# Start-up of the fused decoder step: constant-ready signalling, first input and weight loads, tensor-engine and activation-table warm-up

A Trainium2 kernel in raw Bass, reviewed for correctness before it was run.

## The reference

~~~python
import functools
import jax, jax.numpy as jnp
from jax import lax
import numpy as np
D_MODEL = 1024
BATCH = 1
SEQ = 256
DEPTH = 2
DEC_BATCH = 8
DEC_SEQ = 1
PAST_LEN = 2048
PAGE_SIZE = 128
HEAD_DIM = 64
D_A = 3 * D_MODEL // 8
D_B = D_MODEL // 4
D_C = D_MODEL - D_A - D_B
N_HEADS_B = D_B // HEAD_DIM
CONV_A = 3
CONV_C = 31
CHUNK = 128
D_IN = 3 * D_A + 2 * D_B + 2 * D_C
D_PLE = 256
D_FF = 11 * D_MODEL // 4
N_EXPERTS = 8
TOP_K = 2
D_EXPERT = 2 * D_MODEL
N_DENSE = (DEPTH + 1) // 2
N_MOE = DEPTH // 2
EPS = 1e-6
kernel_name = 'hybrid_conv_chunkmlp_conformer_decoder_step'
def rmsnorm(x, g):
    xf = x.astype(jnp.float32)
    y = xf * lax.rsqrt(jnp.mean(xf * xf, axis=-1, keepdims=True) + EPS)
    return (y * g.astype(jnp.float32)).astype(x.dtype)
def layernorm(x, g, b):
    xf = x.astype(jnp.float32)
    mu = jnp.mean(xf, axis=-1, keepdims=True)
    xc = xf - mu
    var = jnp.mean(xc * xc, axis=-1, keepdims=True)
    y = xc * lax.rsqrt(var + EPS) * g.astype(jnp.float32) + b.astype(jnp.float32)
    return y.astype(x.dtype)
def causal_dwconv(x, prev, w):
    xp = jnp.concatenate([prev.astype(x.dtype), x], axis=1)
    y = lax.conv_general_dilated(
        xp, w[:, None, :].astype(x.dtype), window_strides=(1,), padding='VALID',
        dimension_numbers=('NWC', 'WIO', 'NWC'), feature_group_count=x.shape[-1])
    return y, xp[:, -(w.shape[0] - 1):]
def chunk_mix(v, w_s, b_s):
    n, length, _ = v.shape
    n_chunks = -(-length // CHUNK)
    pad = n_chunks * CHUNK - length
    vp = jnp.pad(v, ((0, 0), (0, pad), (0, 0))).reshape(n, n_chunks, CHUNK, N_HEADS_B, HEAD_DIM)
    mask = jnp.tril(jnp.ones((CHUNK, CHUNK), dtype=bool))
    wm = jnp.where(mask[None], w_s, jnp.zeros_like(w_s)).astype(v.dtype)
    s = jnp.einsum('hts,ncshd->ncthd', wm, vp) + b_s.T[None, None, :, :, None].astype(v.dtype)
    return s.reshape(n, n_chunks * CHUNK, D_B)[:, :length]
def swiglu(x, w_gate, w_up, w_down):
    return (jax.nn.silu(x @ w_gate) * (x @ w_up)) @ w_down
def moe_swiglu(x, w_router, w_gate, w_up, w_down):
    logits = (x @ w_router).astype(jnp.float32)
    top_v, top_i = lax.top_k(logits, TOP_K)
    top_w = jax.nn.softmax(top_v, axis=-1)
    gates = jnp.einsum('...k,...ke->...e', top_w,
                       jax.nn.one_hot(top_i, N_EXPERTS, dtype=jnp.float32)).astype(x.dtype)
    out = jnp.zeros_like(x)
    for e in range(N_EXPERTS):
        out = out + gates[..., e:e + 1] * swiglu(x, w_gate[e], w_up[e], w_down[e])
    return out
def hybrid_layer(h, p_i, prev_a, prev_c, g_mix, w_in, w_conv_a, w_s, b_s, g_ln_b, b_ln_b,
                 w_conv_c, b_conv_c, g_ln_c, b_ln_c, g_out, w_o, g_ffn, ffn,
                 g_ple, w_ple_gate, w_ple_proj):
    n = rmsnorm(h, g_mix)
    z = n @ w_in
    o1, o2, o3 = D_A, 2 * D_A, 3 * D_A
    o4 = o3 + 2 * D_B
    gate_b, gate_c, xa = z[..., :o1], z[..., o1:o2], z[..., o2:o3]
    conv_a, new_a = causal_dwconv(gate_c * xa, prev_a, w_conv_a)
    y_a = gate_b * conv_a
    zb = jax.nn.gelu(z[..., o3:o4])
    u = zb[..., :D_B]
    v = layernorm(zb[..., D_B:], g_ln_b, b_ln_b)
    y_b = u * chunk_mix(v, w_s, b_s)
    zc = z[..., o4:]
    glu = zc[..., :D_C] * jax.nn.sigmoid(zc[..., D_C:])
    conv_c, new_c = causal_dwconv(glu, prev_c, w_conv_c)
    y_c = jax.nn.silu(layernorm(conv_c + b_conv_c, g_ln_c, b_ln_c))
    y = jnp.concatenate([rmsnorm(y_a, g_out[:D_A]),
                         rmsnorm(y_b, g_out[D_A:D_A + D_B]),
                         rmsnorm(y_c, g_out[D_A + D_B:])], axis=-1)
    h = h + y @ w_o
    h = h + ffn(rmsnorm(h, g_ffn))
    h = h + jax.nn.sigmoid(rmsnorm(h, g_ple) @ w_ple_gate) * (p_i @ w_ple_proj)
    return h, new_a, new_c, v
def setup_inputs(seed: int = 0) -> dict:
    key = jax.random.key(seed)
    ks = iter(jax.random.split(key, 40))
    f32 = jnp.float32
    def nrm(shape, scale):
        return jax.random.normal(next(ks), shape, f32) * scale
    def gain(shape):
        return 1.0 + nrm(shape, 0.05)
    return {
        'x_prompt': nrm((BATCH, SEQ, D_MODEL), 1.0),
        'x_sample': nrm((DEC_BATCH, DEC_SEQ, D_MODEL), 1.0),
        'state_conv_a': nrm((DEPTH, DEC_BATCH, CONV_A - 1, D_A), 1.0),
        'state_conv_c': nrm((DEPTH, DEC_BATCH, CONV_C - 1, D_C), 1.0),
        'p_prompt': nrm((DEPTH, BATCH, SEQ, D_PLE), 1.0),
        'p_sample': nrm((DEPTH, DEC_BATCH, DEC_SEQ, D_PLE), 1.0),
        'g_mix': gain((DEPTH, D_MODEL)),
        'w_in': nrm((DEPTH, D_MODEL, D_IN), D_MODEL ** -0.5),
        'w_conv_a': nrm((DEPTH, CONV_A, D_A), CONV_A ** -0.5),
        'w_s': nrm((DEPTH, N_HEADS_B, CHUNK, CHUNK), CHUNK ** -0.5),
        'b_s': 1.0 + nrm((DEPTH, N_HEADS_B, CHUNK), 0.1),
        'g_ln_b': gain((DEPTH, D_B)),
        'b_ln_b': nrm((DEPTH, D_B), 0.02),
        'w_conv_c': nrm((DEPTH, CONV_C, D_C), CONV_C ** -0.5),
        'b_conv_c': nrm((DEPTH, D_C), 0.02),
        'g_ln_c': gain((DEPTH, D_C)),
        'b_ln_c': nrm((DEPTH, D_C), 0.02),
        'g_out': gain((DEPTH, D_MODEL)),
        'w_o': nrm((DEPTH, D_MODEL, D_MODEL), D_MODEL ** -0.5),
        'g_ffn': gain((DEPTH, D_MODEL)),
        'w_ff_gate': nrm((N_DENSE, D_MODEL, D_FF), D_MODEL ** -0.5),
        'w_ff_up': nrm((N_DENSE, D_MODEL, D_FF), D_MODEL ** -0.5),
        'w_ff_down': nrm((N_DENSE, D_FF, D_MODEL), D_FF ** -0.5),
        'w_router': nrm((N_MOE, D_MODEL, N_EXPERTS), D_MODEL ** -0.5),
        'w_ex_gate': nrm((N_MOE, N_EXPERTS, D_MODEL, D_EXPERT), D_MODEL ** -0.5),
        'w_ex_up': nrm((N_MOE, N_EXPERTS, D_MODEL, D_EXPERT), D_MODEL ** -0.5),
        'w_ex_down': nrm((N_MOE, N_EXPERTS, D_EXPERT, D_MODEL), D_EXPERT ** -0.5),
        'g_ple': gain((DEPTH, D_MODEL)),
        'w_ple_gate': nrm((DEPTH, D_MODEL, D_MODEL), D_MODEL ** -0.5),
        'w_ple_proj': nrm((DEPTH, D_PLE, D_MODEL), D_PLE ** -0.5),
        'g_final': gain((D_MODEL,)),
    }
def reference(x_prompt, x_sample, state_conv_a, state_conv_c, p_prompt, p_sample,
              g_mix, w_in, w_conv_a, w_s, b_s, g_ln_b, b_ln_b, w_conv_c, b_conv_c,
              g_ln_c, b_ln_c, g_out, w_o, g_ffn, w_ff_gate, w_ff_up, w_ff_down,
              w_router, w_ex_gate, w_ex_up, w_ex_down, g_ple, w_ple_gate, w_ple_proj,
              g_final):
    hp, hs = x_prompt, x_sample
    na_p, na_s, nc_p, nc_s, nv_s = [], [], [], [], []
    for i in range(DEPTH):
        j = i // 2
        if i % 2 == 0:
            ffn = functools.partial(swiglu, w_gate=w_ff_gate[j], w_up=w_ff_up[j],
                                    w_down=w_ff_down[j])
        else:
            ffn = functools.partial(moe_swiglu, w_router=w_router[j], w_gate=w_ex_gate[j],
                                    w_up=w_ex_up[j], w_down=w_ex_down[j])
        def run(h, p_i, prev_a, prev_c):
            return hybrid_layer(h, p_i, prev_a, prev_c, g_mix[i], w_in[i], w_conv_a[i],
                                w_s[i], b_s[i], g_ln_b[i], b_ln_b[i], w_conv_c[i],
                                b_conv_c[i], g_ln_c[i], b_ln_c[i], g_out[i], w_o[i],
                                g_ffn[i], ffn, g_ple[i], w_ple_gate[i], w_ple_proj[i])
        zeros_a = jnp.zeros((hp.shape[0], CONV_A - 1, D_A), hp.dtype)
        zeros_c = jnp.zeros((hp.shape[0], CONV_C - 1, D_C), hp.dtype)
        hp, a_p, c_p, _ = run(hp, p_prompt[i], zeros_a, zeros_c)
        hs, a_s, c_s, v_s = run(hs, p_sample[i], state_conv_a[i], state_conv_c[i])
        na_p.append(a_p)
        na_s.append(a_s)
        nc_p.append(c_p)
        nc_s.append(c_s)
        nv_s.append(v_s)
    y_prompt = rmsnorm(hp, g_final)
    y_sample = rmsnorm(hs, g_final)
    return (y_prompt, y_sample, jnp.stack(na_p), jnp.stack(na_s), jnp.stack(nc_p),
            jnp.stack(nc_s), jnp.stack(nv_s))
_drawn_inputs = setup_inputs
def setup_inputs(seed=0):
    import zlib
    import numpy as np
    out = dict(_drawn_inputs(seed))
    spreads = {}
    factors = {'b_ln_b': 2.878, 'b_ln_c': 2.879, 'g_ple': 5.619}
    for name, (base, spread) in spreads.items():
        noise = np.random.default_rng([zlib.crc32(name.encode()), seed]).standard_normal(out[name].shape)
        drawn = base * np.exp(spread * noise) if base else spread * noise
        out[name] = __import__('jax').numpy.asarray(drawn.astype(out[name].dtype))
    for name, factor in factors.items():
        out[name] = (out[name] * factor).astype(out[name].dtype)
    return out
~~~

## The kernel before

This version passed the check below.

Parts that the change does not touch are left out, as marked.

~~~python
from contextlib import ExitStack, nullcontext
import concourse.bass as bass
from concourse import mybir
F32 = mybir.dt.float32
F32R = mybir.dt.float32r
I32 = mybir.dt.int32
ALU = mybir.AluOpType
ACT = mybir.ActivationFunctionType
AX_X = mybir.AxisListType.X
P = 128
D_MODEL, SEQ, DEPTH, NB = 1024, 256, 2, 8
HEAD = 64
D_A, D_B = 3 * D_MODEL // 8, D_MODEL // 4
D_C = D_MODEL - D_A - D_B
TAPS_A, TAPS_C = 3, 31
D_PLE, D_FF, N_EXP, D_EXP = 256, 11 * D_MODEL // 4, 8, 2 * D_MODEL
EPS = 1e-6
T = SEQ + NB
KD = D_MODEL // P
CA, CB, CC = D_A // P, D_B // P, D_C // P
NHEAD = D_B // HEAD
CHUNKS = SEQ // P
KF, KE, KP = D_FF // P, D_EXP // P, D_PLE // P
TT = CHUNKS + 1
TOKS = [P] * CHUNKS + [NB]
CAP = 128
ROUNDS = -(-T // CAP)
UNITS = ROUNDS * N_EXP
WBLOCKS = 32
RING = 3
PRE_MOE = (2 * (KD * (3 * CA + 2 * CB + 2 * CC) + KP * KD + KD * KD) + 3 * KF * KD + KD * KD) // WBLOCKS
UNIT_SLOTS = 3 * KE * KD // WBLOCKS
TAIL_SLOTS = KD * KD // WBLOCKS
SLOTS = PRE_MOE + N_EXP * UNIT_SLOTS + TAIL_SLOTS
QBLOCKS = 8
QUARTERS = WBLOCKS // QBLOCKS
SPLITS = 4
AHEAD = SPLITS - 1
UNIT_Q = UNIT_SLOTS * QUARTERS
NG = D_EXP // 512
GROUP_Q = 2 * KD * 4 // QBLOCKS
DOWN_Q0 = NG * GROUP_Q
KH = KF // 2
Y_POOL = 2
ONEHOT_Q = 3
INDEX_Q = 6
INDEXED_Q = 7
ROWS_Q = (28, DOWN_Q0 + 3)
XG_Q = (DOWN_Q0 + 3, DOWN_Q0 + 6)
XG_BANK = (5, 1)
ROW = D_MODEL + 1
LAST = N_EXP - 1
IDS_Q = 1
SPREAD_Q = 8
EARLY_Q = (40, 45)
LAST_BANKS = (2, 4, 3, 5, 6, 7, 0, 1)
assert UNIT_SLOTS % RING == 0 and PRE_MOE % RING == 0 and UNIT_Q % SPLITS == 0 and KF % 2 == 0
PAR = {}
_at = 0
for _name, _n in (("g_mix", KD), ("g_ln_b", CB), ("b_ln_b", CB), ("b_conv_c", CC), ("g_ln_c", CC),
# ... lines 61 to 65 left out
NPAR = _at
NST_A, NST_C = CA * NB * (TAPS_A - 1), CC * NB * (TAPS_C - 1)
N_ZC, N_ZAB = 2 * CC, 3 * CA + 2 * CB
BASE = []
# ... lines 70 to 78 left out
BANKS = 4
_k = {"zc": KD, "zab": KD, "pp": KP, "wo": KD, "ff": KD, "down": KH, "ff2": KD, "down2": KH, "ple": KD}
NEED = []
_t = 0
for _b in BASE:
    _ends = sorted((v, n) for n, v in _b.items())
    for _i, (_v, _n) in enumerate(_ends):
        _stop = _ends[_i + 1][0] if _i + 1 < len(_ends) else _v + KD
        for _c in range(_v, _stop):
            _t += _k[_n]
            NEED.append(-(-_t // QBLOCKS))
DENSE_Q = PRE_MOE * QUARTERS
FP32_Q = [N_ZC + N_ZAB + KP * KD // QBLOCKS + (KD if _l == 0 else 0) for _l in range(DEPTH)]
FP32_FROM = [NEED[_b["zc"]] - 1 for _b in BASE]
def in_fp32(q):
    return any(0 <= q - a < n for a, n in zip(FP32_FROM, FP32_Q))
SPLIT_Q = [q for q in range(DENSE_Q) if not in_fp32(q)]
SPLIT_AT = -len(SPLIT_Q) % SPLITS
# ... lines 97 to 102 left out
def build(nc, wstream, x_in, p_in, par_in, state_in, y_out, a_prompt, a_sample, c_prompt, c_sample, v_sample):
    xn_rows = nc.dram_tensor("xn_rows", [T, ROW], F32, kind="Internal").ap()
    y_rows = nc.dram_tensor("y_rows", [1 + UNITS * CAP, D_MODEL], F32, kind="Internal").ap()
    with ExitStack() as ctx:
        def sb(name, shape, dt=F32):
            return ctx.enter_context(nc.sbuf_tensor(name, shape, dt))
        def sem(name):
            return ctx.enter_context(nc.semaphore(name))
# ... lines 111 to 141 left out
        ident = sb("ident", [P, P])
        eps = sb("eps", [P, 1])
        iota = sb("iota", [P, CAP])
        lt8 = sb("lt8", [P, N_EXP, N_EXP])
# ... lines 146 to 163 left out
        def cut(*shape):
# ... lines 165 to 168 left out
            _s[0] += n
            return v if len(shape) == 1 else v.rearrange(
                "p (a b) -> p a b", b=shape[1]) if len(shape) == 2 else v.rearrange(
                "p (a b c) -> p a b c", b=shape[1], c=shape[2])
        logit = cut(TT, N_EXP)
# ... lines 174 to 189 left out
        most = cut(1)
        warm = cut(2)
        flag = sb("flag", [1, 1], I32)
        slot_tok = sb("slot_tok", [P, 1], I32)
        scales = sb("scales", [P, 2])
        row_scale, out_scale = scales[:, 0:1], scales[:, 1:2]
        slot_gate = sb("slot_gate", [P, 1])
        row_id, late_id = (sb(n, [P, 2, TT], I32) for n in ("row_id", "late_id"))
        assert _s[0] <= 1024
        bank = [ctx.enter_context(nc.psum_tensor(f"bank{i}", [P, 512], F32)) for i in range(8)]
        def col(l, name, i=0):
            o = PAR[name][0] + i
            return par[:, l, o:o + 1]
        def cols(l, name):
            o, n = PAR[name]
            return par[:, l, o:o + n]
        consts = sem("consts_ready")
        loaded = [sem(f"layer_inputs_loaded_{l}") for l in range(DEPTH)]
        par_loaded = [sem(f"parameters_loaded_{l}") for l in range(DEPTH)]
        x_loaded = sem("x_loaded")
        landed = [sem(f"slot_landed_{i}") for i in range(RING)]
        tail_landed = sem("second_tail_slot_landed")
        dense = {n: sem(f"{n}_dense") for n in ("hi", "lo", "used")}
        tail = {n: sem(f"{n}_tail") for n in ("hi", "lo", "used")}
        acc_ready = sem("acc_ready")
        acc_evac = sem("acc_evacuated")
        dve_step = sem("dve_step")
        stored = sem("stored")
        flag_ready = sem("flag_ready")
        y_gained, y_pool, y_out_stored = (sem(n) for n in ("y_gained", "y_products_by_gpsimd", "y_out_stored"))
        late_step = sem("overflow_step")
        L = [{n: sem(f"{n}_{l}") for n in (
            "gh_mix", "sq_mix", "ms", "root", "sigmoid_zc", "glu", "gelu", "taps",
            "mean", "centred", "squared", "variance", "root_v", "scaled", "ln_b", "vt", "vtok", "mixed",
            "y_c", "y_a", "y_b", "ys_sq", "y_ms", "y_root", "y_normed", "yn_hi", "yn", "sq_ffn",
            "gh_ple", "sq_ple", "sig_ple", "tails", "w_sT")} for l in range(DEPTH)]
        L[0].update({n: sem(n) for n in ("gh_ffn", "silu", "hid_f32", "hid_hi", "hid", "hid2")})
        L[1].update({n: sem(n) for n in ("y_fin_sq", "y_fin_h")})
        F = {n: sem(n) for n in ("ms_fin", "root_fin", "y_fin", "normed", "turned", "ntok", "logits",
                                 "exp_in", "exp_out", "member", "ranks", "xn_stored", "row_ids",
                                 "cleared", "logits_t", "logits_copied", "roots_turned", "row_scales", "first_scales")}
        pair_landed = sem("pair_rows_landed")
        F.update({n: sem(n) for n in ("early_turned", "early_added", "spread", "last_y", "sums_turned", "h_added", "hi_ple")})
        M = {n: sem(f"{n}_moe") for n in (
            "hi", "lo", "used", "onehot", "indexed", "slot_tok", "rows_landed", "rows_turned", "xg_hi", "xg_lo",
            "gate", "up", "silu", "htok", "turned", "hexp_hi", "hexp_lo", "down", "y_tok", "y_stored", "y_free", "moves", "first_scale", "row_scale")}
        def quarter_at(q):
            return ring[:, q // QUARTERS % RING, q % QUARTERS * (QBLOCKS * P):(q % QUARTERS + 1) * (QBLOCKS * P)]
        block = ctx.enter_context(nc.Block())
        @block.sync
        def _(sp):
            sp.dma_start(h[:, :, :], x_in).then_inc(x_loaded, 16)
            def layer_inputs(l):
                sp.dma_start(sta[:, :, :, :], state_in[l, :, 0:NST_A].rearrange(
                    "p (c b k) -> p c b k", c=CA, b=NB)).then_inc(loaded[l], 16)
                sp.dma_start(stc[:, :, :, :], state_in[l, :, NST_A:NST_A + NST_C].rearrange(
                    "p (c b k) -> p c b k", c=CC, b=NB)).then_inc(loaded[l], 16)
                sp.dma_start(pe_in[:, :, :], p_in[l]).then_inc(loaded[l], 16)
            def load(slot, pos, landed=landed):
                sp.dma_start(ring[:, pos], wstream[bass.ds(slot, 1)].rearrange("s p n -> p (s n)")
                             if not isinstance(slot, int) else wstream[slot]).then_inc(
                                 landed[pos] if isinstance(landed, list) else landed, 16)
            sp.dma_start(par[:, 0, :], par_in[0]).then_inc(par_loaded[0], 16)
            load(0, 0)
            layer_inputs(0)
            for s in range(1, RING):
                load(s, s)
            def wait_consumed(slot):
                qs = range(slot * QUARTERS, (slot + 1) * QUARTERS)
                whole = [q for q in qs if in_fp32(q)]
                if whole:
                    sp.wait_ge(acc_ready, sum(n <= whole[-1] + 1 for n in NEED))
                if len(whole) < QUARTERS:
                    sp.wait_ge(dense["lo"], splits(qs.stop))
            def dense_slots(first, end):
                for s in range(first, end):
                    wait_consumed(s - RING)
                    load(s, s % RING)
            middle = PRE_MOE // 2
            dense_slots(RING, middle)
            sp.wait_ge(acc_ready, BASE[0]["pp"] + KD)
            sp.wait_ge(L[0]["glu"], 2 * CC)
            sp.dma_start(par[:, 1, :], par_in[1]).then_inc(par_loaded[1], 16)
            layer_inputs(1)
            dense_slots(middle, PRE_MOE)
            def unit_slots(e, base, js):
                for j in js:
                    sp.wait_ge(M["lo"], base * QUARTERS + QUARTERS * (j + 1 - RING))
                    load(e * UNIT_SLOTS + (PRE_MOE + j), j % RING)
            def tail_slots(slots_before):
                for j in range(TAIL_SLOTS):
                    sp.wait_ge(M["lo"], QUARTERS * (slots_before + j + 1 - RING))
                    load(SLOTS - TAIL_SLOTS + j, j, tail_landed if j else landed[0])
            for j in range(RING):
                wait_consumed(PRE_MOE + j - RING)
                load(PRE_MOE + j, j)
            sp.wait_ge(F["row_scales"], 1)
            for j in range(TT):
                sp.wait_ge(F["ntok"], 2 * TT)
                sp.dma_start(xn_rows[j * P:j * P + TOKS[j], :], ntok[0:TOKS[j], j, :]).then_inc(F["xn_stored"], 16)
            with sp.Fori(0, N_EXP - 1) as u:
                unit_slots(u, u * UNIT_SLOTS, range(RING, UNIT_SLOTS + RING))
            unit_slots(N_EXP - 1, (N_EXP - 1) * UNIT_SLOTS, range(RING, UNIT_SLOTS))
            sp.wait_ge(flag_ready, 1)
            some = sp.value_load(flag[0:1, 0:1], min_val=0, max_val=1)
            with sp.If(some > 0):
                for r in range(1, ROUNDS):
                    for j in range(RING):
                        sp.wait_ge(M["lo"], QUARTERS * (r * N_EXP * UNIT_SLOTS + j + 1 - RING))
                        load(PRE_MOE + j, j)
                    with sp.Fori(0, N_EXP - 1) as u:
                        unit_slots(u, u * UNIT_SLOTS + r * N_EXP * UNIT_SLOTS, range(RING, UNIT_SLOTS + RING))
                    unit_slots(N_EXP - 1, ((r + 1) * N_EXP - 1) * UNIT_SLOTS, range(RING, UNIT_SLOTS))
                tail_slots(UNITS * UNIT_SLOTS)
            with sp.If(some < 1):
                tail_slots(N_EXP * UNIT_SLOTS)
            for c in range(0, KD, 4):
                sp.wait_ge(F["y_fin"], min(c + 4, KD - Y_POOL))
                if c:
                    sp.wait_ge(y_pool, Y_POOL)
                sp.dma_start(y_out[:, c:c + 4, :], ycat[:, c:c + 4, :]).then_inc(y_out_stored, 16)
            sp.wait_ge(y_out_stored, 2 * 16)
        @block.gpsimd
        def _(pool):
            for d, t in ones.items():
                pool.memset(t[:, :], 1.0 / d).then_inc(consts, 1)
            pool.memset(eps[:, :], EPS).then_inc(consts, 1)
            pool.memset(scales[:, :], 1.0).then_inc(consts, 1)
            pool.memset(ident[:, :], 0.0).then_inc(consts, 1)
            pool.memset(before[:, :], 1.0).then_inc(consts, 1)
            pool.memset(lt8[:, :, :], 1.0).then_inc(consts, 1)
            pool.memset(apad[:, :, 0:TAPS_A - 1], 0.0).then_inc(consts, 1)
            pool.memset(cpad[:, :, 0:TAPS_C - 1], 0.0).then_inc(consts, 1)
            pool.iota(iota[:, :], [[1, CAP]], base=0, channel_multiplier=0,
                      allow_small_or_imprecise_dtypes=True).then_inc(consts, 1)
            pool.iota(slot_info[:, :, :, 0], [[P, TT], [0, UNITS + 1]], base=0, channel_multiplier=1,
                      allow_small_or_imprecise_dtypes=True).then_inc(consts, 1)
            pool.iota(first_row, [[CAP, N_EXP]], base=1, channel_multiplier=0,
                      allow_small_or_imprecise_dtypes=True).then_inc(consts, 1)
            n = len(ones) + 10
            pool.wait_ge(consts, n)
            pool.affine_select(out=ident[:, :], in_=ident[:, :], compare_op=ALU.not_equal, fill=1.0,
                               base=0, pattern=[[-1, P]], channel_multiplier=1).then_inc(consts, 1)
            pool.affine_select(out=before[:, :], in_=before[:, :], compare_op=ALU.is_gt, fill=0.0,
                               base=0, pattern=[[1, P]], channel_multiplier=-1).then_inc(consts, 1)
            pool.affine_select(out=lt8[:, :, :], in_=lt8[:, :, :], compare_op=ALU.is_gt, fill=0.0,
                               base=0, pattern=[[1, N_EXP], [-1, N_EXP]], channel_multiplier=0).then_inc(consts, 1)
            for l in range(DEPTH):
                S = L[l]
                pool.wait_ge(par_loaded[l], 16)
                v = cols(l, "w_sT").rearrange("p (h t) -> p h t", t=P)
                pool.affine_select(out=v, in_=v, compare_op=ALU.is_ge, fill=0.0, base=0,
                                   pattern=[[0, NHEAD], [1, P]], channel_multiplier=-1).then_inc(S["w_sT"], 1)
                pool.wait_ge(S["glu"], 2 * CC)
                pool.dma_start(c_prompt[l], cpad[:, :, SEQ:SEQ + TAPS_C - 1]).then_inc(stored, 16)
                pool.dma_start(c_sample[l], xc[:, :, :, :]).then_inc(stored, 16)
# ... lines 346 to 459 left out
        def experts(pe, S, first, end):
# ... lines 461 to 502 left out
            with nullcontext(first) if last_unit else pe.Fori(first, end) as u:
                for q in range(UNIT_Q):
                    pos = q % SPLITS
                    n, r = divmod(q, GROUP_Q)
                    if q < 4 and q % 2 == 0:
                        pe.wait_ge(S["xg_lo"], 2 * u + (q // 2 + 1))
                    elif q < DOWN_Q0 and r == 0:
                        if n > 1:
                            pe.wait_ge(S["htok"], NG * u + (n - 1))
                    elif q >= DOWN_Q0 and (q - DOWN_Q0) % 4 == 0:
                        if q == DOWN_Q0:
                            pe.wait_ge(S["y_tok"], 2 * u + 2)
                        pe.wait_ge(S["hexp_lo"], NG * u + ((q - DOWN_Q0) // 4 + 1))
                    pe.wait_ge(S["lo"], UNIT_Q * u + (q + 1))
                    for i in range(2):
                        cols_ = slice(i * 512, (i + 1) * 512)
                        if q < DOWN_Q0:
                            k, last = 2 * (r % 4) + i, KD - 1
# ... lines 521 to 529 left out
                        if k == last:
                            mm.then_inc(S["down"] if q >= DOWN_Q0 else S["up"] if r // 4 else S["gate"], 1)
                    if q >= GROUP_Q and r == 1 and n <= NG:
                        turn(n - 1, u)
                    if last_unit and q == SPREAD_Q:
                        spread_onehot()
                    if last_unit and q in EARLY_Q:
                        turn_sums(EARLY_Q.index(q))
                    if q == INDEX_Q and not last_unit:
                        pe.wait_ge(S["onehot"], u + 2)
                        index_slots(u + 1)
                    if q in ROWS_Q and not last_unit:
                        half = ROWS_Q.index(q)
                        if half == 0:
                            pe.wait_ge(S["rows_landed"], 16 * u + 16)
                        turn_rows(half)
        @block.tensor
        def _(pe):
            at = [0]
            def block_of(S, q, w):
                return (whi[:, q % SPLITS, w * P:(w + 1) * P], wlo[:, q % SPLITS, w * P:(w + 1) * P])
            def project_fp32(first_chunk, n_chunks, rows, waits=None):
                for i in range(n_chunks):
                    c = first_chunk + i
                    if c >= BANKS:
                        pe.wait_ge(acc_evac, c - BANKS + 1)
                    for k in range(len(rows)):
                        q, w = divmod(at[0], QBLOCKS)
                        s = q // QUARTERS
                        assert in_fp32(q)
                        if at[0] % WBLOCKS == 0 or (w == 0 and not in_fp32(q - 1)):
                            pe.wait_ge(landed[s % RING], 16 * (s // RING + 1))
                        if i == 0 and waits:
                            pe.wait_ge(waits, k + 1)
                        mm = pe.matmul(bank[c % BANKS][:, 0:T], quarter_at(q)[:, w * P:(w + 1) * P], rows[k],
                                       start=(k == 0), stop=(k == len(rows) - 1))
                        at[0] += 1
                    mm.then_inc(acc_ready, 1)
            def project(first_chunk, n_chunks, hi, lo, waits=None, S=dense, after=None):
                for i in range(n_chunks):
                    c = first_chunk + i
                    if c >= BANKS:
                        pe.wait_ge(acc_evac, c - BANKS + 1)
                    out = bank[c % BANKS][:, 0:T]
                    for k in range(len(hi)):
                        q, w = divmod(at[0], QBLOCKS)
                        if S is dense:
                            q = splits(q)
                        if w == 0:
                            pe.wait_ge(S["lo"], q + 1)
                        if S is dense:
                            q += SPLIT_AT
                        if i == 0 and waits:
                            pe.wait_ge(waits, k + 1)
                        wh, wl = block_of(S, q, w)
# ... lines 585 to 587 left out
                        pe.matmul(out, wh, lo[k], start=False, stop=False)
                        mm = pe.matmul(out, wl, hi[k], start=False, stop=(k == len(hi) - 1))
                        at[0] += 1
                        if k == len(hi) - 1:
                            mm.then_inc(acc_ready, 1)
                        if after:
                            after(k)
            def average(out, d, srcs, signal, waits=None):
                for k, s in enumerate(srcs):
                    if waits:
                        pe.wait_ge(waits[0], waits[1] + k)
                    mm = pe.matmul(out[:, 0:T], ones[d][:, :], s, start=(k == 0), stop=(k == len(srcs) - 1))
                mm.then_inc(signal, 1)
            def both(a, b, n):
                return [a[:, k, :] for k in range(n)], [b[:, k, :] for k in range(n)]
            ghs = both(gh_hi, gh_lo, KD)
            mix = both(hid_hi, hid_lo, KD)
            pe.wait_ge(consts, len(ones) + 13)
            for l in range(DEPTH):
                S, B = L[l], BASE[l]
                average(bank[4], D_MODEL, [sq[:, k, :] for k in range(KD)], S["ms"], (S["sq_mix"], 1))
                project_fp32(B["zc"], N_ZC, gz, S["gh_mix"])
                project_fp32(B["zab"], 2 * CB, gz)
                average(bank[5], D_B, [zb[:, c, :] for c in range(CB)], S["mean"], (S["gelu"], 1))
                project_fp32(B["zab"] + 2 * CB, 2, gz)
                pe.wait_ge(S["squared"], 1)
                average(bank[5], D_B, [sq[:, c, :] for c in range(CB)], S["variance"])
                project_fp32(B["zab"] + 2 * CB + 2, 3 * CA - 2, gz)
                pe.wait_ge(S["ln_b"], CB)
                for t in range(CHUNKS):
                    for c in range(CB):
                        mm = pe.transpose(bank[5][:, (t * CB + c) * P:(t * CB + c + 1) * P],
                                          lnb[:, c, t * P:(t + 1) * P], ident[:, :])
# ... lines 621 to 629 left out
                for t in range(CHUNKS):
                    for c in range(CB):
                        for j in range(2):
                            mm = pe.matmul(bank[6 + t][:, (c * 2 + j) * P:(c * 2 + j + 1) * P],
                                           vtok[:, t, c * P:(c + 1) * P], wsT[:, 2 * c + j, :], start=True, stop=True)
                mm.then_inc(S["mixed"], 1)
                pe.wait_ge(S["squared"], 2)
# ... lines 637 to 661 left out
                else:
# ... lines 663 to 669 left out
                    for k in range(KD):
                        pe.wait_ge(F["last_y"], k // 4 + 1)
                        pe.matmul(bank[LAST_BANKS[k]][:, 0:T], y_tok[:, k * P:(k + 1) * P], spread, start=True,
                                  stop=True).then_inc(F["sums_turned"], 1)
                    with pe.If(some > 0):
                        experts(pe, M, N_EXP, UNITS)
# ... lines 676 to 702 left out
        def expert_functions(act, S, first, end):
            def high(u, q):
                s = q // QUARTERS
                if q % QUARTERS == 0:
                    act.wait_ge(landed[s % RING], u * (16 * UNIT_SLOTS // RING) + 16 * (s // RING + 1 + PRE_MOE // RING))
                act.wait_ge(S["used"], UNIT_Q * u + (q + 2))
                nc.scalar.activation(whi[:, q % SPLITS, :], quarter_at(q), ACT.Copy).then_inc(S["hi"], 1)
# ... lines 710 to 723 left out
            with nullcontext(first) if last_unit else act.Fori(first, end) as u:
                nc.scalar.activation(warm[:, 0:1], eps[:, :], ACT.Silu)
                for q in range(UNIT_Q):
# ... lines 727 to 734 left out
                    if q == 2:
# ... lines 736 to 739 left out
                        nc.scalar.activation(out_scale, x_rows[:, D_MODEL:ROW], ACT.Copy, scale=slot_gate[:, 0:1]).then_inc(
                            S["row_scale"], 1)
                    if r == 4 and n < NG:
                        act.wait_ge(S["gate"], NG * u + (n + 1))
                        if n == 0:
# ... lines 745 to 747 left out
                        nc.scalar.activation(sg, bank[2 * (n % 2)][:, :], ACT.Silu, scale=row_scale).then_inc(
                            S["silu"], 1)
                    if last_unit and q == SPREAD_Q + 2:
                        act.wait_ge(F["early_turned"], 1)
                        nc.scalar.activation(spread, bank[5][:, 0:T], ACT.Copy).then_inc(F["spread"], 1)
                    for half in range(2):
                        if q == XG_Q[half] and not last_unit:
                            act.wait_ge(S["up"], NG * u + NG)
                            act.wait_ge(S["rows_turned"], 2 * u + (half + 3))
# ... lines 757 to 761 left out
        def _(act):
            def root_of(src, dst, ready, signal):
                act.wait_ge(*ready)
                nc.scalar.activation(dst, src[:, 0:T], ACT.Sqrt, bias=eps[:, :]).then_inc(signal, 1)
            done_hi = [0]
            def high_upto(n, S=dense):
                for i in range(done_hi[0], n):
                    q = SPLIT_Q[i] if S is dense else (PRE_MOE + N_EXP * UNIT_SLOTS) * QUARTERS + i
                    s = q // QUARTERS
                    if S is not dense and q % QUARTERS == 0:
                        act.wait_ge(tail_landed, 16)
                    if S is dense and (q % QUARTERS == 0 or in_fp32(q - 1)):
                        act.wait_ge(landed[s % RING], 16 * (s // RING + 1))
                    if i >= SPLITS:
                        act.wait_ge(S["used"], i - SPLITS + 2)
                    at = (i + SPLIT_AT if S is dense else i) % SPLITS
                    nc.scalar.activation(whi[:, at, :], quarter_at(q), ACT.Copy).then_inc(S["hi"], 1)
                done_hi[0] = max(done_hi[0], n)
            def embedding_rows(l, k):
                chunk = BASE[l]["pp"] + k
                act.wait_ge(acc_ready, chunk + 1)
                act.wait_ge(acc_evac, chunk)
                if k == 0:
                    act.wait_ge(L[l]["taps"], 1)
                nc.scalar.activation(pp[:, k, :], bank[chunk % BANKS][:, 0:T], ACT.Copy).then_inc(acc_evac, 1)
            def token_rows(j, half, b):
                act.wait_ge(F["turned"], half * CHUNKS + j + 1 if j < CHUNKS else 2 * CHUNKS + half + 1)
                if half == 0:
                    act.wait_ge(S["yn"], KD)
                if j == CHUNKS:
                    act.wait_ge(F["cleared"], 2)
                nc.scalar.activation(ntok[0:TOKS[j], j, half * 512:(half + 1) * 512], bank[b][0:TOKS[j], :],
                                     ACT.Copy).then_inc(F["ntok"], 1)
            def final_rows(k):
                nc.scalar.activation(ycat[:, k, :], h[:, k, :], ACT.Copy, scale=col(0, "g_final", k)).then_inc(y_gained, 1)
            act.wait_ge(consts, len(ones) + 13)
            act.wait_ge(x_loaded, 16)
            for k in range(KD):
                nc.scalar.activation(sq[:, k, :], h[:, k, :], ACT.Square).then_inc(L[0]["sq_mix"], 1)
            for l in range(DEPTH):
                S, B = L[l], BASE[l]
                root_of(bank[4], root[:, :], (S["ms"], 1), S["root"])
                for c in range(CC):
                    high_upto(dense_quarters(B["zc"] + 2 * c + 1))
                    act.wait_ge(acc_evac, B["zc"] + 2 * c + 2)
                    nc.scalar.activation(sig[:, c % 2, :], pp[:, 2 * c + 1, :], ACT.Sigmoid).then_inc(S["sigmoid_zc"], 1)
                    if c == 0:
                        continue
                    if c == 1:
                        act.wait_ge(S["glu"], 2)
                for c in range(CB):
                    high_upto(dense_quarters(B["zab"] + c))
                    act.wait_ge(acc_evac, B["zab"] + c + 1)
                    nc.scalar.activation(zb[:, c, :], ycat[:, c, :], ACT.Gelu_apprx_tanh).then_inc(S["gelu"], 1)
# ... lines 816 to 837 left out
                def square_rows(g, ready):
                    act.wait_ge(*ready)
                    c = slice(rows[g][0], rows[g][-1] + 1)
                    nc.scalar.activation(sq[:, c, :], ycat[:, c, :], ACT.Square).then_inc(S["ys_sq"], 1)
                def high_rows(g):
# ... lines 843 to 861 left out
                for k in range(KD):
                    high_upto(dense_quarters(B["wo"] + k))
                    q = k - (KD - AHEAD)
                    if l and q >= 0:
                        if q == 0:
                            act.wait_ge(landed[0], 16 * (PRE_MOE // RING + 1))
                        act.wait_ge(dense["used"], len(SPLIT_Q) - SPLITS + q + 2)
                        nc.scalar.activation(whi[:, q, :], quarter_at(q), ACT.Copy).then_inc(M["hi"], 1)
                    act.wait_ge(acc_evac, B["wo"] + k + 1)
# ... lines 871 to 1043 left out
        def expert_rows(dve, link, S, first, end):
# ... lines 1045 to 1076 left out
            with nullcontext(first) if last_unit else dve.Fori(first, end) as u:
                for q in range(UNIT_Q):
                    n, r = divmod(q, GROUP_Q)
                    if r == 0 and 1 <= n <= NG:
                        dve.wait_ge(S["up"], NG * u + n)
                        dve.wait_ge(S["silu"], NG * u + n)
                        v.tensor_tensor(htok[(n - 1) % 2], sg, bank[2 * ((n - 1) % 2) + 1][:, :],
                                        ALU.mult).then_inc(S["htok"], 1)
                    elif r == 2 and 1 <= n <= NG:
                        c = slice(4 * n - 4, 4 * n)
                        dve.wait_ge(S["hexp_hi"], NG * u + n)
                        v.tensor_tensor(hexp_lo[:, c, :].rearrange("p c t -> p (c t)"), bank[4][:, :],
# ... lines 1089 to 1091 left out
                    for half in range(2):
                        if q == XG_Q[half] and not last_unit:
                            dve.wait_ge(S["xg_hi"], 2 * u + (half + 3))
                            gathered_low(half)
                    if last_unit:
                        if q == IDS_Q:
                            early_rows(link)
                        for half in range(2):
                            if q == EARLY_Q[half] + 1:
                                for b in range(4):
                                    k = half * 4 + b
                                    dve.wait_ge(F["early_turned"], k + 2)
                                    v.tensor_tensor(h[:, k, :], h[:, k, :], bank[b][:, 0:T], ALU.add).then_inc(
                                        F["early_added"], 1)
                    elif q == ONEHOT_Q:
                        one_hot(u + 1)
                    elif q == INDEXED_Q:
                        slots_indexed(u + 1)
        @block.vector
        def _(dve):
# ... lines 1112 to 1121 left out
            def low_upto(n, S=dense):
                for i in range(done_lo[0], n):
                    q = SPLIT_Q[i] if S is dense else (PRE_MOE + N_EXP * UNIT_SLOTS) * QUARTERS + i
                    at = (i + SPLIT_AT if S is dense else i) % SPLITS
                    dve.wait_ge(S["hi"], i + 1)
                    nc.vector.tensor_tensor(wlo[:, at, :], quarter_at(q), whi[:, at, :].bitcast(F32),
                                            ALU.subtract).then_inc(S["lo"], 1)
                done_lo[0] = max(done_lo[0], n)
# ... lines 1130 to 1133 left out
            def mix_gain(l, k):
                nc.vector.tensor_scalar(gz[k], h[:, k, :], col(l, "g_mix", k), None, ALU.mult).then_inc(L[l]["gh_mix"], 1)
            def reciprocal_root(ready, dst=rstd, src=root[:, :]):
                dve.wait_ge(*ready)
                link(nc.vector.reciprocal(dst[:, :], src))
            def evacuate(chunk, dst, scale=rstd):
                if chunk < BASE[1]["ple"]:
                    low_upto(splits(NEED[chunk]))
                dve.wait_ge(acc_ready, chunk + 1)
                nc.vector.tensor_tensor(dst, bank[chunk % BANKS][:, 0:T], scale[:, :], ALU.mult).then_inc(acc_evac, 1)
            def add_to_h(chunk, k):
                low_upto(splits(NEED[chunk]))
                dve.wait_ge(acc_ready, chunk + 1)
                nc.vector.tensor_tensor(h[:, k, :], h[:, k, :], bank[chunk % BANKS][:, 0:T], ALU.add).then_inc(acc_evac, 1)
                dve.wait_ge(acc_evac, chunk + 1)
            dve.wait_ge(consts, len(ones) + 13)
            dve.wait_ge(x_loaded, 16)
            dve.wait_ge(par_loaded[0], 16)
            for k in range(KD):
                mix_gain(0, k)
            for l in range(DEPTH):
                S, B = L[l], BASE[l]
                dve.wait_ge(par_loaded[l], 16)
                dve.wait_ge(loaded[l], 48)
                if l:
                    dve.wait_ge(L[l - 1]["tails"], 1)
                nc.vector.tensor_copy(xa[:, :, :, 0:TAPS_A - 1], sta[:, :, :, :])
                link(nc.vector.tensor_copy(xc[:, :, :, 0:TAPS_C - 1], stc[:, :, :, :]))
                reciprocal_root((S["root"], 1))
                wc = cols(l, "w_conv_c").rearrange("p (c k) -> p c k", k=TAPS_C)
                last = [0] * CC
                taps_left = [iter(range(TAPS_C)) for _ in range(CC)]
                turn_of = [0]
                def some_taps(n, chunks=CC):
                    missed = 0
                    while n and missed < chunks:
                        c = turn_of[0] % chunks
                        turn_of[0] += 1
# ... lines 1172 to 1223 left out
                for c in range(CA):
# ... lines 1225 to 1228 left out
                    evacuate(at + 2 * c + 1, pp[:, 7, :])
                    dve.wait_ge(acc_evac, at + 2 * c + 2)
                    nc.vector.tensor_tensor(apad[:, c, TAPS_A - 1:], pp[:, 6, 0:SEQ], pp[:, 7, 0:SEQ], ALU.mult)
                    link(nc.vector.tensor_tensor(xa[:, c, :, TAPS_A - 1], pp[:, 6, SEQ:T], pp[:, 7, SEQ:T], ALU.mult))
# ... lines 1233 to 1241 left out
                def mix_a(c):
# ... lines 1243 to 1250 left out
                    link(nc.vector.tensor_reduce(up[:, 0, SEQ:T], pv, AX_X, ALU.add))
                    dve.wait_ge(acc_evac, at + 2 * CA + c + 1)
                    i = nc.vector.tensor_tensor(ycat[:, c, :], ycat[:, c, :], up[:, 0, :], ALU.mult)
                    if c == CA - 1:
# ... lines 1255 to 1440 left out
def kernel(**inputs):
# ... lines 1442 to 1501 left out
    aps = [nc.dram_tensor(n, v.shape, F32, kind="ExternalInput").ap() for n, v in arrays.items()]
    aps += [nc.dram_tensor(n, s, F32, kind="ExternalOutput").ap() for n, s in outs.items()]
# ... lines 1504 to 1515 left out
~~~

## The change

The change shortens the head of the kernel. It loads `x_in` in two halves and the first weight slot as a first quarter plus the remainder, each piece with its own signal, so squaring, gain scaling and the first projection start on partial data. The ones matrices get a semaphore of their own, so the tensor engine can run ten dummy matmuls to raise its clock while other constants and inputs arrive. The scalar engine also issues a dummy `Sqrt` early, so its table load overlaps the input DMA.

~~~diff
--- before.py
+++ after.py
@@ -41,8 +41,9 @@
 GROUP_Q = 2 * KD * 4 // QBLOCKS
 DOWN_Q0 = NG * GROUP_Q
 KH = KF // 2
 Y_POOL = 2
+WARM_UP = 10
 ONEHOT_Q = 3
 INDEX_Q = 6
 INDEXED_Q = 7
 ROWS_Q = (28, DOWN_Q0 + 3)
@@ -203,11 +204,13 @@
         def cols(l, name):
             o, n = PAR[name]
             return par[:, l, o:o + n]
         consts = sem("consts_ready")
+        ones_ready = sem("ones_ready")
         loaded = [sem(f"layer_inputs_loaded_{l}") for l in range(DEPTH)]
         par_loaded = [sem(f"parameters_loaded_{l}") for l in range(DEPTH)]
-        x_loaded = sem("x_loaded")
+        x_loaded = [sem(f"x_loaded_{i}") for i in range(2)]
+        first_quarter = sem("first_quarter_landed")
         landed = [sem(f"slot_landed_{i}") for i in range(RING)]
         tail_landed = sem("second_tail_slot_landed")
         dense = {n: sem(f"{n}_dense") for n in ("hi", "lo", "used")}
         tail = {n: sem(f"{n}_tail") for n in ("hi", "lo", "used")}
@@ -237,9 +240,11 @@
             return ring[:, q // QUARTERS % RING, q % QUARTERS * (QBLOCKS * P):(q % QUARTERS + 1) * (QBLOCKS * P)]
         block = ctx.enter_context(nc.Block())
         @block.sync
         def _(sp):
-            sp.dma_start(h[:, :, :], x_in).then_inc(x_loaded, 16)
+            for i in range(2):
+                c = slice(i * KD // 2, (i + 1) * KD // 2)
+                sp.dma_start(h[:, c, :], x_in[:, c, :]).then_inc(x_loaded[i], 16)
             def layer_inputs(l):
                 sp.dma_start(sta[:, :, :, :], state_in[l, :, 0:NST_A].rearrange(
                     "p (c b k) -> p c b k", c=CA, b=NB)).then_inc(loaded[l], 16)
                 sp.dma_start(stc[:, :, :, :], state_in[l, :, NST_A:NST_A + NST_C].rearrange(
@@ -249,9 +254,11 @@
                 sp.dma_start(ring[:, pos], wstream[bass.ds(slot, 1)].rearrange("s p n -> p (s n)")
                              if not isinstance(slot, int) else wstream[slot]).then_inc(
                                  landed[pos] if isinstance(landed, list) else landed, 16)
             sp.dma_start(par[:, 0, :], par_in[0]).then_inc(par_loaded[0], 16)
-            load(0, 0)
+            n = QBLOCKS * P
+            sp.dma_start(ring[:, 0, 0:n], wstream[0][:, 0:n]).then_inc(first_quarter, 16)
+            sp.dma_start(ring[:, 0, n:], wstream[0][:, n:]).then_inc(landed[0], 16)
             layer_inputs(0)
             for s in range(1, RING):
                 load(s, s)
             def wait_consumed(slot):
@@ -311,9 +318,9 @@
             sp.wait_ge(y_out_stored, 2 * 16)
         @block.gpsimd
         def _(pool):
             for d, t in ones.items():
-                pool.memset(t[:, :], 1.0 / d).then_inc(consts, 1)
+                pool.memset(t[:, :], 1.0 / d).then_inc(ones_ready, 1)
             pool.memset(eps[:, :], EPS).then_inc(consts, 1)
             pool.memset(scales[:, :], 1.0).then_inc(consts, 1)
             pool.memset(ident[:, :], 0.0).then_inc(consts, 1)
             pool.memset(before[:, :], 1.0).then_inc(consts, 1)
@@ -325,10 +332,9 @@
             pool.iota(slot_info[:, :, :, 0], [[P, TT], [0, UNITS + 1]], base=0, channel_multiplier=1,
                       allow_small_or_imprecise_dtypes=True).then_inc(consts, 1)
             pool.iota(first_row, [[CAP, N_EXP]], base=1, channel_multiplier=0,
                       allow_small_or_imprecise_dtypes=True).then_inc(consts, 1)
-            n = len(ones) + 10
-            pool.wait_ge(consts, n)
+            pool.wait_ge(consts, 10)
             pool.affine_select(out=ident[:, :], in_=ident[:, :], compare_op=ALU.not_equal, fill=1.0,
                                base=0, pattern=[[-1, P]], channel_multiplier=1).then_inc(consts, 1)
             pool.affine_select(out=before[:, :], in_=before[:, :], compare_op=ALU.is_gt, fill=0.0,
                                base=0, pattern=[[1, P]], channel_multiplier=-1).then_inc(consts, 1)
@@ -556,9 +562,11 @@
                     for k in range(len(rows)):
                         q, w = divmod(at[0], QBLOCKS)
                         s = q // QUARTERS
                         assert in_fp32(q)
-                        if at[0] % WBLOCKS == 0 or (w == 0 and not in_fp32(q - 1)):
+                        if at[0] == 0:
+                            pe.wait_ge(first_quarter, 16)
+                        elif at[0] % WBLOCKS == 0 or at[0] == QBLOCKS or (w == 0 and not in_fp32(q - 1)):
                             pe.wait_ge(landed[s % RING], 16 * (s // RING + 1))
                         if i == 0 and waits:
                             pe.wait_ge(waits, k + 1)
                         mm = pe.matmul(bank[c % BANKS][:, 0:T], quarter_at(q)[:, w * P:(w + 1) * P], rows[k],
@@ -601,9 +609,12 @@
             def both(a, b, n):
                 return [a[:, k, :] for k in range(n)], [b[:, k, :] for k in range(n)]
             ghs = both(gh_hi, gh_lo, KD)
             mix = both(hid_hi, hid_lo, KD)
-            pe.wait_ge(consts, len(ones) + 13)
+            pe.wait_ge(ones_ready, len(ones))
+            for _ in range(WARM_UP):
+                pe.matmul(bank[7][:, 0:P], ones[1][:, :], ones[1][:, :], start=True, stop=True)
+            pe.wait_ge(consts, 13)
             for l in range(DEPTH):
                 S, B = L[l], BASE[l]
                 average(bank[4], D_MODEL, [sq[:, k, :] for k in range(KD)], S["ms"], (S["sq_mix"], 1))
                 project_fp32(B["zc"], N_ZC, gz, S["gh_mix"])
@@ -793,11 +804,13 @@
                 nc.scalar.activation(ntok[0:TOKS[j], j, half * 512:(half + 1) * 512], bank[b][0:TOKS[j], :],
                                      ACT.Copy).then_inc(F["ntok"], 1)
             def final_rows(k):
                 nc.scalar.activation(ycat[:, k, :], h[:, k, :], ACT.Copy, scale=col(0, "g_final", k)).then_inc(y_gained, 1)
-            act.wait_ge(consts, len(ones) + 13)
-            act.wait_ge(x_loaded, 16)
+            act.wait_ge(consts, 13)
+            nc.scalar.activation(warm[:, 0:1], eps[:, :], ACT.Sqrt)
             for k in range(KD):
+                if k % 4 == 0:
+                    act.wait_ge(x_loaded[k // 4], 16)
                 nc.scalar.activation(sq[:, k, :], h[:, k, :], ACT.Square).then_inc(L[0]["sq_mix"], 1)
             for l in range(DEPTH):
                 S, B = L[l], BASE[l]
                 root_of(bank[4], root[:, :], (S["ms"], 1), S["root"])
@@ -1145,12 +1158,13 @@
                 low_upto(splits(NEED[chunk]))
                 dve.wait_ge(acc_ready, chunk + 1)
                 nc.vector.tensor_tensor(h[:, k, :], h[:, k, :], bank[chunk % BANKS][:, 0:T], ALU.add).then_inc(acc_evac, 1)
                 dve.wait_ge(acc_evac, chunk + 1)
-            dve.wait_ge(consts, len(ones) + 13)
-            dve.wait_ge(x_loaded, 16)
+            dve.wait_ge(consts, 13)
             dve.wait_ge(par_loaded[0], 16)
             for k in range(KD):
+                if k % 4 == 0:
+                    dve.wait_ge(x_loaded[k // 4], 16)
                 mix_gain(0, k)
             for l in range(DEPTH):
                 S, B = L[l], BASE[l]
                 dve.wait_ge(par_loaded[l], 16)
~~~

## The check

The check is the build for the chip, then a run in the instruction-level simulator with its race detector on. The run must end, and the outputs must be finite and agree with the reference within bounds. The ways it can end:

A. it passes
B. a data race: two accesses to the same memory (SBUF, PSUM or DRAM) that nothing orders, a PSUM bank conflict among them
C. a semaphore race: a wait that different increments can meet, or an increment or clear that is not ordered with a wait and can change what the wait sees
D. deadlock or hang: instructions wait on each other for ever, whether the build finds the cycle, the simulator stops, or the run times out
E. NaN or inf turns up in an output or on the way
F. wrong values: finite, but they differ from the reference by more than the check allows
G. a read of memory that was never written or still holds another tile's data, or an access out of bounds
H. the build refuses the kernel: no space, an operand or instruction that the hardware rules do not allow, or a check of the builder such as low-precision accumulation
I. the chip stops the program with an error

## The review, before the run

**Constant counts.** The `ones` memsets now increment `ones_ready`.
- What remains on `consts` before the pool wait is seven memsets (`eps`, `scales`, `ident`, `before`, `lt8`, `apad`, `cpad`) and three iotas. That is 10, which matches `pool.wait_ge(consts, 10)`.
- The three `affine_select` calls bring it to 13, which matches the PE, ACT and DVE waits.
- The selects are issued only after 10 is reached, so 13 cannot be met early by a mixture of increments.
- `ones_ready` reaches exactly `len(ones)`, and its only visible wait asks for all of it.

**Readers of `ones`.** Visible reads are PE matmuls, all behind `pe.wait_ge(ones_ready, len(ones))`. A later reader on another engine would be ordered through PE: its first `average` signals `ms`, ACT waits for that, and DVE waits for `root`. The pool's wait no longer counts these memsets, and its selects do not touch those tiles.

**`x_loaded` halves.** The slices are 0:4 and 4:8.
- ACT and DVE both wait on `x_loaded[k // 4]` when `k % 4 == 0`, so k=0..3 follow half 0 and k=4..7 follow half 1.
- Each semaphore has one DMA and one wait value of 16.
- DVE has waited for both halves before any later in-place add to `h`.

**First weight slot.** `ring[:, 0, 0:1024]` signals `first_quarter`; `ring[:, 0, 1024:4096]` signals `landed[0]`.
- In `project_fp32`, blocks 0..7 are quarter 0, behind `first_quarter`. Block 8 (i=1, k=0) takes the new `at[0] == QBLOCKS` branch and waits for `landed[0]` >= 16. Blocks 8..31 follow in order, and block 32 waits for `landed[1]`.
- `at` is never reset between layers, so each special case fires once.
- `landed[0]` still receives 16 per slot, so later formulas `16 * (s // RING + 1)` and the expert-loop offsets are unchanged.
- `NEED[0]` is 1, so `FP32_FROM[0]` is 0 and quarters 0..3 are all read by `project_fp32`. No ACT split path reads this slot on the strength of `landed[0]` alone.

**Reuse of ring position 0.** `wait_consumed(0)` waits for `acc_ready` >= 4, since `NEED` begins 1, 2, 3, 4. By then PE has passed both landing waits and finished all 32 blocks. The slot-3 DMA is therefore ordered after both first DMAs and after the reads.

**Warm-up matmuls.** They write `bank[7][:, 0:P]` with `start=True, stop=True`, and nobody reads the result.
- The projections rotate through banks 0..3, and the averages shown use 4 and 5. The first visible real use of bank 7 is `bank[6 + t]` for `mixed`, also PE, also with `start=True`. The Trainium skill's TensorE page says matmuls complete in program order, which orders these overwrites.
- No other engine reaches bank 7 before `mixed`. The operands are finite, and the output is 128 by 128 fp32, inside one bank.

**Dummy `Sqrt`.** It reads `eps` after `consts` 13 and writes `warm[:, 0:1]`, which ACT already writes in `expert_functions` and nothing shown reads.
- `warm` comes from `cut`, whose backing tensor is not shown. `first_row` is passed to the start-up iota as a bare view, which suggests it comes from the same allocator and must survive until routing. A dedicated tensor is the likely reading.
- Even with an alias, the DVE writers behind the wait for `root` follow this instruction.

**Numerics and shapes.** No arithmetic is altered. `wstream[0][:, 0:n]` and `ring[:, 0, 0:n]` are both [128, 1024], and the remainder is [128, 3072] on both sides. Sync's local `n` does not clash with the generator variable in `wait_consumed`.

**Resources.** Three semaphores are added. The visible list comes to about 150 before the change, against the 256 on the core, of which some are reserved.

**Least trusted place.** The warm-up line needs `ones[1]` to exist as a [128, 128] tile, and its definition is not shown. An all-ones matrix is a natural tool for routing prefix sums, and `1.0 / d` fits a key of 1. A left-out use of the old `consts` total, of `x_loaded` as a single semaphore, or of the pool's removed `n` would stop or hang the program; every use in view has been converted.

Chances: A 91%, B 3%, C 1%, D 1%, E 0.5%, F 0.5%, G 1%, H 1.5%, I 0.5%.

Forecast: A.

## The result

The version passed the check. It also gave the right result on a Trainium2 chip.

## Which parts matter

Each of these was run through the same check:

- the change without its part at lines 253 to 315 (from `load(0, 0)`) of the kernel before: deadlocked ("DeadlockException: Deadlock detected! / simulate(): machine quiescent with 45 timeline(s) still parked — deadlock: /   core 0 I-5572: parked on SemWait { wait: SyncWait { sync_type: semaphore, id: 130, ant_name: Some("ms_0"), wait_mode: sem_ge_imm, wait_value: Some(1), wait_reg: None }, receive_overhead_ns: 8 }")

## Why

The change moves signals, so the question is whether each moved increment still meets its wait.

**`ones_ready` and `consts`.** The pool now runs `pool.memset(t[:, :], 1.0 / d).then_inc(ones_ready, 1)`, and PE starts with `pe.wait_ge(ones_ready, len(ones))`. What is left on `consts` is seven memsets and three iotas, 10 in all, which `pool.wait_ge(consts, 10)` demands in full. Three `affine_select` calls then make 13, the value that PE, ACT and DVE wait for.

The run with a part left out bears on this. Lines 253 to 315 of the kernel before hold two old lines: `load(0, 0)` and the memset that signalled `consts`. With both restored and the rest of the change kept, nothing increments `ones_ready` or `first_quarter`.

In code order, PE first waits on `ones_ready`, then runs the warm-up matmuls, then waits on `consts`, and only then reaches the `average` whose last matmul increments `S["ms"]`. ACT passes `consts`, writes its squares and parks in `root_of` on `(S["ms"], 1)`. So ACT waits for PE, and PE waits for an increment that nothing issues.

The tool text shows a wait on `ms_0` for value 1, which fits ACT. It does not print PE's own wait; that comes from the code. PE would have met the missing `first_quarter` later, so that half of the part was never reached in this run.

**First weight slot.** Blocks 0 to 7 follow `pe.wait_ge(first_quarter, 16)`. Block 8 meets `at[0] == QBLOCKS` and waits for `landed[0]` at 16. Without that term block 8 would have no wait: 8 % 32 is not 0, and quarter 0 is fp32. Blocks 8 to 31 would then read columns with no wait ordering them after the DMA (not run).

The first quarter has its own semaphore, so slot 0 still gives `landed[0]` exactly 16. Had both pieces added 16 there, every later `16 * (s // RING + 1)` on that position would be met one load too soon (not run).

**Reuse of ring position 0.** `wait_consumed(0)` asks for `acc_ready` at 4. Four chunks of eight blocks are all 32 blocks of the slot, and PE passed both landing waits on the way. The refill therefore follows both DMAs and all reads.

**Input halves.** Each half has its own semaphore and one wait value, and ACT and DVE both wait at k = 0 and k = 4. The Trainium skill's DMA page warns that two DMAs in flight on one semaphore can fill each other's count. One shared semaphore with a wait for 16 would have had that weakness (not run).

**Warm-up writes.** The matmuls write `bank[7][:, 0:P]`, and no visible line reads that result. The first visible later writer of bank 7 is the `mixed` matmul, on the same engine and with `start=True`. The dummy `Sqrt` reads `eps` only after `consts` reaches 13, and writes `warm`, whose one other visible writer is also ACT.

**Not settled.** The two lines of the part were not left out separately. The quarter split, the input halves, the warm-up matmuls and the dummy `Sqrt` were not tested one by one; for these the full pass and the code are the support.

## On a chip

The version gave the right result on a Trainium2 chip, so correctness does not rest on the simulator alone. Neither result shows whether the warm-up pays: the Trainium skill's TensorE page puts the clock release at about 3.4 µs of sustained activity in a free-running window, and no timing of the ten matmuls or of the early table load is shown.

## The review in hindsight

The review was right. The deciding steps were the two counts: 10 and 13 on `consts` with the `ones` memsets moved away, and the block-by-block walk of the first slot, which found that block 8 waits for `landed[0]` through the new `at[0] == QBLOCKS` term.

It also named the danger that the later run bears out. It said that a use of the old signals left unconverted "would stop or hang the program". The run with lines 253 to 315 restored is a case of that kind, with the producer rather than a waiter left on the old signal, and it deadlocked.

The doubt kept for last, whether `ones[1]` exists as a [128, 128] tile, is closed by the pass, since the build had to accept that matmul.

## What to carry to other kernels

When a semaphore is split in two, recount both halves: the increments that stay, the increments that move, and every wait on either. Moving the waits without the increments parks the first waiter, and the tool may name a different wait further down the chain, as `ms_0` was named here. When a load is cut into pieces, give each piece in flight its own semaphore, keep the old semaphore's total per slot unchanged, and find the first read of each piece.
